# A change to a kernel

A Trainium2 kernel in Tile. Each change is traced through the code before it is run; then its result is given, and at the end why.

## The inputs

From the reference program:

~~~python
D_MODEL = 1024
BATCH = 1
SEQ = 512
DEPTH = 2
N_EVEN = (DEPTH + 1) // 2
N_ODD = DEPTH // 2
D_PLE = 256
D_FF = 4 * D_MODEL
DN_ALPHA = (2.0 * DEPTH) ** 0.25
DN_BETA = (8.0 * DEPTH) ** -0.25
LN_EPS = 1e-5
NEG = -1e30
A_HEADS = 4
A_DH = D_MODEL // 8
A_W = A_HEADS * A_DH
A_CONV = 4
A_CHUNK = 64
B_HEADS = 8
B_DH = 64
B_W = B_HEADS * B_DH
B_KV = 2
B_HPG = B_HEADS // B_KV
B_KVW = B_KV * B_DH
B_CMP_LEN = 32
B_CMP_STRIDE = 16
B_CMP_HID = 128
B_SEL_BLK = 64
B_SEL_N = 16
B_WIN = 512
B_QBLK = 64
C_HEADS = 8
C_DN = 128
C_DR = 64
C_DV = 128
C_QL = 512
C_KVL = 256
C_IDX_HEADS = 8
C_IDX_DH = 64
C_IDX_DR = 32
C_TOPK = 256
C_QBLK = 128
ROPE_BASE = 10000.0
EVEN_SIZES = (A_W, A_W, A_W, A_W, A_HEADS, A_HEADS, B_W, B_KVW, B_KVW, B_KVW, B_KVW, B_KVW, B_KVW, 3 * B_HEADS)
ODD_SIZES = (C_QL, C_KVL, C_DR, C_IDX_DH, C_IDX_HEADS)
D_MIX = D_MODEL
HG_HEADS = 4
HG_DK = 64
HG_DV = 64
HG_QK = HG_HEADS * HG_DK
HG_W = HG_HEADS * HG_DV
GD_HEADS = 4
GD_DK = 128
GD_DV = 128
def setup_inputs(seed=0):
    out = dict(first_inputs(seed))
    for name, value in second_inputs(seed + 1).items():
        if name != "x":
            out[name + "_2"] = value
    return out
def setup_inputs(seed=0):
    import zlib
    import numpy as np
    out = dict(_drawn_inputs(seed))
    spreads = {}
    factors = {'e_a_i_b': 8.0,
     'e_a_norm': 8.0,
     'e_b_cmp_pos': 8.0,
     'e_b_cmp_w1': 4.584,
     'e_b_g_b': 8.0,
     'o_q_norm': 8.0,
     'o_kv_norm': 8.0,
     'o_w_iq': 3.028,
     'o_ik_g': 8.0,
     'o_ik_b': 8.0,
     'norm_ffn1_2': 4.694,
     'norm_mix_2': 2.804,
     'hg_norm_w_2': 8.0,
     'gd_norm_w_2': 5.548,
     'rg_br_2': 8.0,
     'rg_bi_2': 5.247,
     'norm_ffn2_2': 6.059,
     'norm_final_2': 2.823}
    for name, (base, spread) in spreads.items():
        noise = np.random.default_rng([zlib.crc32(name.encode()), seed]).standard_normal(out[name].shape)
        drawn = base * np.exp(spread * noise) if base else spread * noise
        out[name] = jnp.asarray(drawn.astype(out[name].dtype))
    for name, factor in factors.items():
        out[name] = (out[name] * factor).astype(out[name].dtype)
    return out
~~~

## The kernel

This version passes the check below. Parts that the changes do not touch are left out, as marked.

~~~python
import math
from contextlib import ExitStack
import numpy as np
import concourse.bass as bass
from concourse import mybir
F32 = mybir.dt.float32
F32R = mybir.dt.float32r
I32 = mybir.dt.int32
AF = mybir.ActivationFunctionType
OP = mybir.AluOpType
AX = mybir.AxisListType
PSUM = bass.MemoryType.PSUM
T = 512
D = 1024
KD = 8
DFF1 = 4096
DFF2 = 2816
CH = 512
NCH = 1104
NCOL = 332
NROW = 168
LOOK = 3
NEG = -1e30
ALPHA = (2.0 * 2) ** 0.25
LN_EPS = 1e-5
EPS = 1e-6
C_ID, C_U, C_NEG, C_LV, C_CMA, C_CM1, C_INV = 0, 128, 256, 384, 1408, 1536, 1664
C_N = 1712
def constants():
    c = np.zeros((128, C_N), np.float32)
    i = np.arange(128)
    c[:, C_ID:C_ID + 128] = np.eye(128)
    c[:, C_U:C_U + 128] = i[:, None] <= i[None, :]
    c[:, C_NEG:C_NEG + 128] = np.where(i[None, :] > i[:, None], NEG, 0.0)
    for l in range(7):
# ... lines 36 to 42 stand in the diff
        c[:, C_CMA + 32 * q:C_CMA + 32 * q + 32] = np.where(ok, 0.0, NEG)
        c[:, C_CM1 + 32 * q:C_CM1 + 32 * q + 32] = ok
    for o, d in ((0, 64), (32, 32)):
        inv = np.float32(10000.0) ** (-np.arange(0, d, 2, dtype=np.float32) / np.float32(d))
        c[:, C_INV + o:C_INV + o + d // 2] = inv[None, :].astype(np.float32)
    return c
HT = ([("kz%d%d" % (b, g), 1) for b in range(2) for g in range(2)] + [("bq%d" % c, 1) for c in range(4)] + [("aq%d" % c, 1) for c in range(8)]
      + [("so%d" % c, 1) for c in range(4)] + [("n_p", 8), ("VA", 4)],
      [("CQHL", 8), ("TMP", 8), ("QN", 8), ("QRF", 4), ("ZI", 4)])
class Parts:
    def __init__(self, parts):
        self.parts = parts
    def __getitem__(self, i):
        return self.parts[i[1]]
class K:
    def __init__(self, tc, ap, inp):
        self.tc, self.nc, self.ap, self.inp = tc, tc.nc, ap, inp
        self.es = ExitStack()
        self.wall = np.zeros((NCH, 128, CH), np.float32)
        self.cols_a = np.zeros((128, NCOL), np.float32)
        self.rows_a = np.zeros((1, NROW), np.float32)
        self.ncol = 0
        self.nrow = 0
        self.wpos = 0
        self.wemit = 0
        self.look = LOOK
        self.wt = {}
    def pool(self, name, bufs, **k):
        return self.es.enter_context(self.tc.tile_pool(name=name, bufs=bufs, **k))
    def wfill(self, upto, pin=lambda i: i):
        nc = self.nc
        while self.wemit < min(upto, NCH):
# ... lines 75 to 80 left out
            pin(nc.vector.tensor_tensor(out=lo, in0=raw, in1=hi.bitcast(F32), op=OP.subtract))
# ... lines 82 to 96 left out
    def cols(self, v):
        v = np.asarray(v, np.float32)
        if v.ndim == 1:
            v = v.reshape(-1, 128).T if v.size % 128 == 0 else np.pad(v, (0, 128 - v.size))[:, None]
# ... lines 101 to 106 left out
    def rows(self, pool, v, name):
        v = np.asarray(v, np.float32).reshape(-1)
# ... lines 109 to 113 left out
        a = self.ap['rows']
# ... lines 115 to 120 left out
    def bank(self, tag):
        return self.p_ps[tag].tile([128, 512], F32, name="p" + tag)
# ... lines 123 to 126 left out
    def fms(self, xh, xl, ws, order=None):
        n = ws[0].shape[0] // 128
        pss = [self.dps() for _ in ws]
        order = order or list(range(n))
        for j, k in enumerate(order):
# ... lines 132 to 137 left out
        for ps in pss:
# ... lines 139 to 141 left out
    def tm(self, xh, xl, w):
        n, N = w.shape[0] // 128, w.shape[1]
        pss = [self.bank(z) for z in "ddds"]
        for k in range(n):
            wh, wl = self.w(w[k * 128:(k + 1) * 128])
            for i in range(4):
                s = slice(i * 128, i * 128 + 128)
                self.mm3(pss[i][:, :N], xh[:, k, s], xl[:, k, s], wh, wl, k == 0, k == n - 1)
        return pss
    def rowb(self, out, col):
        self.nc.tensor.matmul(out, col.to_broadcast([128, 128]), self.ID, start=True, stop=True)
# ... lines 153 to 159 left out
    def weave(self, *items):
        live = [[g, n, 0] for g, n in items]
        while live:
            live.sort(key=lambda e: e[2] / e[1])
            for e in live:
                try:
                    r = next(e[0])
                except StopIteration:
                    live.remove(e)
                    break
                if r is not False:
                    e[2] += 1
                    break
            else:
                raise RuntimeError("nothing can go on")
# ... lines 175 to 179 left out
    def conv(self, t, ps, rb, cw, half, bias=None):
# ... lines 181 to 183 left out
        if rb is None:
            nc.scalar.activation(pad[:, 4:], ps, AF.Copy, scale=half)
        else:
            nc.vector.scalar_tensor_tensor(out=pad[:, 4:], in0=ps, scalar=half, in1=rb, op0=OP.mult, op1=OP.mult)
        if bias is None:
            nc.scalar.activation(t, pad[:, 4:4 + T], AF.Copy, scale=cw[:, 3:4])
# ... lines 190 to 195 left out
        t.matmul(ps, ah, bh, start=first, stop=False)
        t.matmul(ps, ah, bl, start=False, stop=False)
        t.matmul(ps, al, bh, start=False, stop=last)
    def fm(self, xh, xl, w, tag="d"):
        ps = self.bank(tag)
        n = w.shape[0] // 128
        w = np.pad(w, ((0, 0), (0, 128 - w.shape[1])))
# ... lines 203 to 206 left out
    def split(self, hi, lo, src):
        self.nc.scalar.activation(hi, src, AF.Copy)
        self.nc.vector.tensor_tensor(out=lo, in0=src, in1=hi.bitcast(F32), op=OP.subtract)
    def tr(self, out, src, kp=128):
        self.nc.tensor.transpose(out, src, self.ID[:kp, :kp])
    def rsqrt(self, pool, v, n, name):
        nc = self.nc
        y = pool.tile([128, n], F32, name=name + "y")
        nc.vector.tensor_scalar(y.bitcast(I32), v.bitcast(I32), -0.5, float(0x5f3759df), op0=OP.mult, op1=OP.add)
# ... lines 216 to 245 left out
    def ln_begin(self, acc, alpha):
# ... lines 247 to 249 left out
        sh = self.p_x.tile([128, T], F32, name="rb")
        nc.scalar.activation(sh, pm, AF.Copy, scale=2.0)
        nc.vector.scalar_tensor_tensor(out=acc, in0=sh, scalar=-4.0, in1=acc, op0=OP.mult, op1=OP.add)
        for c in (4, 5, 6, 7, 0, 1, 2, 3):
            if c >= 4 and alpha is not None:
                nc.vector.scalar_tensor_tensor(out=X[:, c], in0=X[:, c], scalar=alpha, in1=sh, op0=OP.mult, op1=OP.subtract)
            else:
                nc.vector.tensor_tensor(out=X[:, c], in0=X[:, c], in1=sh, op=OP.subtract)
# ... lines 258 to 269 left out
    def resid_norm(self, pss, alpha, g, b, fill):
# ... lines 271 to 273 left out
        for c, ps in enumerate(pss):
            if c < 4 and alpha is not None:
# ... lines 276 to 280 left out
            elif c < 7:
# ... lines 282 to 284 left out
            elif 3 < c < 7:
# ... lines 286 to 292 left out
        sl = [slice(i * 128, (i + 1) * 128) for i in range(4)]
        def total(out, a):
            for i, s in enumerate(sl):
# ... lines 296 to 310 left out
        pin(nc.vector.scalar_tensor_tensor(out=v, in0=pv[:, 0:4], scalar=LN_EPS, in1=v, op0=OP.add, op1=OP.subtract))
# ... lines 312 to 318 left out
        sub = lambda e, c: e.tensor_tensor(out=X[:, c], in0=X[:, c], in1=nb, op=OP.subtract)
# ... lines 320 to 328 left out
        XH, XL = self.xhl()
        def mul(c):
            z = X[:, c] if c > 1 else self.p_wk.tile([128, T], F32, name="t0")
            pin(nc.vector.tensor_tensor(out=z, in0=X[:, c], in1=rb if c else pr, op=OP.mult))
            pin(nc.scalar.activation(XH[:, c], z, AF.Identity, bias=b[:, c:c + 1], scale=g[:, c:c + 1]))
            if c > 1:
                pin(nc.scalar.activation(X[:, c], z, AF.Identity, bias=b[:, c:c + 1], scale=g[:, c:c + 1]))
# ... lines 336 to 341 left out
        def low(e, c):
            i = e.tensor_tensor(out=XL[:, c], in0=X[:, c], in1=XH[:, c].bitcast(F32), op=OP.subtract)
            if e is nc.vector:
# ... lines 345 to 369 left out
    def rms_begin(self, g):
        nc, X = self.nc, self.X
        XH, XL = self.xhl()
        acc = self.p_x.tile([128, T], F32, name="acc")
        for c in range(8):
            nc.scalar.activation(XH[:, c], X[:, c], AF.Copy, scale=g[:, c:c + 1])
            nc.vector.scalar_tensor_tensor(out=XL[:, c], in0=X[:, c], scalar=g[:, c:c + 1], in1=XH[:, c].bitcast(F32), op0=OP.mult, op1=OP.subtract)
# ... lines 377 to 393 left out
    def first_layer(self, i):
# ... lines 395 to 397 left out
        with ExitStack() as es:
            pool = es.enter_context(TP("mix"))
            if i == 0:
                XH, XL = self.xhl()
# ... lines 402 to 423 left out
            if self.ap.get('stop') == "mix%d" % i:
                for c, ps in enumerate(pss):
                    nc.vector.scalar_tensor_tensor(out=self.X[:, c], in0=self.X[:, c], scalar=ALPHA, in1=ps, op0=OP.mult, op1=OP.add)
                return self.stop("mix%d" % i)
            XH, XL = self.resid_norm(pss, ALPHA, self.cols(inp['ln1_g'][i]), self.cols(inp['ln1_b'][i]), ple)
# ... lines 429 to 431 left out
            for half in range(2):
# ... lines 433 to 438 left out
                for m, ps in enumerate(self.fm_seq(XH, XL, [w1[:, o + m * 128:o + (m + 1) * 128] for m in range(16)])):
# ... lines 440 to 445 left out
                if half == 0:
                    for c, ps in enumerate(pss):
                        nc.vector.scalar_tensor_tensor(out=self.X[:, c], in0=self.X[:, c], scalar=ALPHA, in1=ps, op0=OP.mult, op1=OP.add)
            XH, XL = self.resid_norm(pss, None, self.cols(inp['ln2_g'][i]), self.cols(inp['ln2_b'][i]), ple)
            assert not left
            for m, ps in enumerate(self.fm_seq(XH, XL, split8(inp['ple_gate_w'][i]))):
# ... lines 452 to 455 left out
            if i == 0:
                XH, XL = self.xhl()
# ... lines 458 to 461 left out
    def rope(self, wk, dst, x1, x2, c, s, nh, name):
        nc = self.nc
        sh = [128, nh, x1.shape[-1]]
        cb, sb = c[:, None, :].to_broadcast(sh), s[:, None, :].to_broadcast(sh)
        a, b = wk.tile(sh, F32, name=name + "a"), wk.tile(sh, F32, name=name + "b")
# ... lines 467 to 469 left out
        nc.vector.tensor_tensor(out=dst[:, :, 0:h], in0=a, in1=b, op=OP.subtract)
        a, b = wk.tile(sh, F32, name=name + "a"), wk.tile(sh, F32, name=name + "b")
# ... lines 472 to 474 left out
    def rope_tables(self, mp, wk):
        nc = self.nc
        pi32 = wk.tile([128, 4], I32, name="rt_p")
# ... lines 478 to 487 left out
        c2 = float(np.float32(np.round((two_pi - c1) * 2 ** 21) / 2 ** 21))
        c3 = float(np.float32(two_pi - c1 - c2))
        magic = 12582912.0
        for name, q, sh in (("cos", 0.25, math.pi / 2), ("sin", 0.0, 0.0)):
# ... lines 492 to 494 left out
            nc.vector.tensor_scalar(k, k, magic, None, op0=OP.subtract)
# ... lines 496 to 499 left out
            if sh:
                nc.vector.tensor_scalar(r, r, sh, None, op0=OP.add)
# ... lines 502 to 505 left out
    def ffn(self, i, n):
        nc, inp = self.nc, self.inp
        with ExitStack() as es:
# ... lines 509 to 517 left out
            for j, ps in enumerate(self.fm_seq(XH, XL, ws)):
# ... lines 519 to 533 left out
    def sum_sq(self, m):
        nc = self.nc
        if m == 0:
# ... lines 537 to 539 left out
            nc.scalar.activation(self.X[:, 0], self.X[:, 0], AF.Copy, scale=self.g[:, 0:1])
# ... lines 541 to 543 left out
        nc.scalar.activation(self.X[:, m], self.X[:, m], AF.Copy, scale=self.g[:, m:m + 1])
        if m < 7:
            nc.gpsimd.tensor_tensor(out=self.acc, in0=self.acc, in1=self.sq7, op=OP.add)
    def softplus(self, wk, x, out, n, name):
# ... lines 548 to 550 left out
        nc.scalar.activation(t, t, AF.Exp, scale=-1.0)
# ... lines 552 to 554 left out
        nc.vector.scalar_tensor_tensor(out=d, in0=u, scalar=-1.0, in1=t, op0=OP.add, op1=OP.subtract)
# ... lines 556 to 559 left out
        nc.vector.tensor_tensor(out=u, in0=u, in1=d, op=OP.subtract)
        nc.vector.scalar_tensor_tensor(out=out, in0=x, scalar=0.0, in1=u, op0=OP.max, op1=OP.add)
    def final(self):
        nc, X = self.nc, self.X
        pc = self.mps()
        for i in range(4):
            s = slice(i * 128, (i + 1) * 128)
# ... lines 567 to 573 left out
        for i in range(4):
            for b in range(2):
# ... lines 576 to 581 left out
                else:
                    nc.scalar.activation(o, pt, AF.Copy, scale=y[:, i:i + 1])
                (nc.scalar if n % 2 else nc.sync).dma_start(out=self.ap['out'][i * 128:(i + 1) * 128, b * 512:(b + 1) * 512], in_=o)
                n += 1
    def even_mixer(self, mp, XH, XL):
        nc, inp = self.nc, self.inp
        w = inp['e_w_in'][0]
        o_q, o_k, o_v, o_o, o_i, o_f, o_bq, o_kc, o_vc, o_ks, o_vs, o_kw, o_vw, o_g = np.cumsum(
# ... lines 590 to 609 left out
        with ExitStack() as es:
            c1 = es.enter_context(self.tc.tile_pool(name="ec1", bufs=1, reuse_waits="tile"))
            bg_r = self.rows(c1, inp['e_b_g_b'][0], "bg_r")
            ib, fb = self.cols(inp['e_a_i_b'][0]), self.cols(inp['e_a_f_b'][0])
            U2 = []
            p3 = self.fms(XH, XL, [cut(o, 128) for o in (o_kc, o_vc, o_ks)])
# ... lines 616 to 618 left out
            selected(0, p3[2])
            for j in range(2):
                ps = p3[j]
# ... lines 622 to 635 left out
            pss = self.tm(XH, XL, np.concatenate([cut(o_vs, 128), cut(o_vw, 128), cut(o_g, 24), cut(o_i, 4), cut(o_f, 4)], 1))
# ... lines 637 to 641 left out
            nc.scalar.activation(GT, GT, AF.Tanh, scale=0.5)
            nc.vector.tensor_scalar(GT, GT, 0.5, 0.5, op0=OP.mult, op1=OP.add)
            for j in range(2):
# ... lines 645 to 656 left out
                for g in range(2):
                    gs = slice(g * 64, g * 64 + 64)
# ... lines 659 to 674 left out
            nc.scalar.activation(ta, ta, AF.Exp, scale=-1.0)
            nc.scalar.activation(ta, ta, AF.Ln, bias=1.0)
            nc.vector.scalar_tensor_tensor(out=fr, in0=fr, scalar=0.0, in1=ta, op0=OP.min, op1=OP.subtract)
            nc.vector.tensor_tensor_scan(tb, fr, Z4, 0.0, op0=OP.add, op1=OP.add)
            nc.vector.tensor_tensor(out=ms, in0=ms, in1=tb, op=OP.subtract)
            nc.vector.tensor_tensor_scan(ta, ms, Z4, 0.0, op0=OP.max, op1=OP.max)
            nc.vector.scalar_tensor_tensor(out=tb, in0=tb, scalar=-1.0, in1=ta, op0=OP.mult, op1=OP.subtract)
            pc = self.bank("s")
            for i in range(4):
                qs = slice(i * 128, (i + 1) * 128)
# ... lines 685 to 688 left out
            nc.scalar.activation(fcol.rearrange("p a b -> p (a b)"), pc[:, 16:32], AF.Exp)
            nc.vector.tensor_scalar(rcol.rearrange("p a b -> p (a b)"), pc[:, 32:48], -1.0, None, op0=OP.mult)
            selected(1, self.fm(XH, XL, cut(o_kw, 128)))
            for c in range(4):
                ps = self.fm(XH, XL, np.concatenate([cut(o_bq + c * 64, 64), cut(o_bq + (c + 4) * 64, 64)], 1))
                nc.scalar.activation(BQ[c], ps, AF.Copy, scale=64 ** -0.5)
# ... lines 695 to 700 left out
        SO = [mp.tile([128, T], F32, name="so%d" % m) for m in range(4)]
        done = set()
        ngc = self.cols(inp['e_a_norm'][0])
        def dense():
            for h in range(4):
# ... lines 706 to 711 left out
                nc.scalar.activation(SO[h], ps, AF.Tanh, scale=0.5)
                done.add(h)
                yield
        with ExitStack() as es:
            wk = es.enter_context(self.tc.tile_pool(name="ewk", bufs=2, reuse_waits="tile"))
            self.weave((dense(), 17), (self.nsa(wk, mp, BQ, BH, K0, KZ, VSW, GT, KC, VC, NG, RES), 128),
                       (self.mlstm(wk, done, QK, VA, rcol, mcol, fcol, U, SO, ngc, RES), 35))
# ... lines 719 to 728 left out
    def mlstm(self, wk, done, QK, VA, rcol, mcol, fcol, U, SO, ngc, RES):
        nc = self.nc
        for h in range(4):
# ... lines 732 to 739 left out
            ST = wk.tile([128, 10, 128], F32, name="ml_s")
            off = [0, 4, 7, 9]
            for s in range(4):
                n = T - 128 * s
                st = ST[:, off[s]:off[s] + 4 - s].rearrange("p a b -> p (a b)")
# ... lines 745 to 749 left out
                nc.scalar.activation(W[:, :n], W[:, :n], AF.Exp)
# ... lines 751 to 757 left out
            for p in range(2):
                po = self.bank("t")
                for t in (2 * p, 2 * p + 1):
                    o = 256 * (t % 2)
                    for s in range(t + 1):
                        nc.tensor.matmul(po[:, o:o + 129], ST[:, off[s] + t - s], VA[:, s, h], start=s == 0, stop=s == t)
                ts = slice(2 * p, 2 * p + 2)
# ... lines 765 to 769 left out
                for t in (2 * p, 2 * p + 1):
                    o = 256 * (t % 2)
                    nc.scalar.activation(hc[:, t], po[:, o:o + 128], AF.Copy, scale=den[:, t:t + 1])
# ... lines 773 to 781 left out
            for t in range(4):
                nc.vector.tensor_scalar(hc[:, t], hc[:, t], mv[:, t, 0:1], y[:, t:t + 1], op0=OP.subtract, op1=OP.mult)
                self.tr(pt[:, t * 128:(t + 1) * 128], hc[:, t])
            nc.scalar.activation(RES[:, h], pt, AF.Copy, scale=ngc[:, h:h + 1])
            nc.vector.scalar_tensor_tensor(out=RES[:, h], in0=SO[h], scalar=1.0, in1=RES[:, h], op0=OP.add, op1=OP.mult)
            yield
    def nsa(self, wk, mp, BQ, BH, K0, KZ, VSW, GT, KC, VC, NG, RES):
# ... lines 789 to 795 left out
        def cmp_scores(i):
            qs = slice(i * 128, i * 128 + 128)
# ... lines 798 to 802 left out
            nc.vector.tensor_tensor(out=E, in0=pc[:, :256].rearrange("p (h m) -> p h m", h=8),
                                    in1=CMA[:, None, i * 32:i * 32 + 32].to_broadcast(S8), op=OP.add)
            mx = wk.tile([128, 8], F32, name="n_mx")
            nc.vector.tensor_reduce(out=mx, in_=E, axis=AX.X, op=OP.max)
            nc.vector.tensor_tensor(out=E, in0=E, in1=mx[:, :, None].to_broadcast(S8), op=OP.subtract)
            nc.scalar.activation(E, E, AF.Exp)
# ... lines 809 to 812 left out
            nc.gpsimd.tensor_tensor(out=E, in0=E, in1=CM1[:, None, i * 32:i * 32 + 32].to_broadcast(S8), op=OP.mult)
            nc.gpsimd.tensor_tensor(out=E, in0=E, in1=mx[:, :, None].to_broadcast(S8), op=OP.mult)
            return E
        def cmp_pv(i, E):
            po[i] = self.bank("o")
            for g in range(2):
# ... lines 819 to 823 left out
                o = slice(g * 64, g * 64 + 64)
                nc.tensor.matmul(po[i][o], VC[:, o], et, start=True, stop=False)
        def pv(u):
# ... lines 827 to 839 left out
            if b == 1 and g == 1:
                qs = slice(i * 128, i * 128 + 128)
                nc.scalar.activation(RES[:, 4:8, qs], po.pop(i).rearrange("p (c q) -> p c q", c=4), AF.Copy)
        n_unit = 0
        for i in range(4):
            qs = slice(i * 128, i * 128 + 128)
# ... lines 846 to 848 left out
            for b in range(2):
                for g in range(2):
# ... lines 851 to 853 left out
                    for c in range(4):
                        h = g * 4 + c
                        pS = self.bank("s")
                        gs = slice(g * 64, g * 64 + 64)
# ... lines 858 to 867 left out
                        nc.scalar.activation(Pt[:, :n], pS[:, :n], AF.Exp, bias=nm, accum_out=sm)
# ... lines 869 to 881 left out
    def odd_mixer_in(self, mp, wk, w, XH, XL):
# ... lines 883 to 898 left out
        ig = self.rows(mp, inp['o_ik_g'][0], "ig_r")
        ibr = self.rows(mp, inp['o_ik_b'][0], "ib_r")
# ... lines 901 to 903 left out
        def normed(src, n, vo, dim, gain, H, L):
# ... lines 905 to 907 left out
            for c in range(n):
# ... lines 909 to 911 left out
                nc.scalar.activation(H[:, c], pt, AF.Copy, scale=gain[:, c:c + 1])
                nc.vector.scalar_tensor_tensor(out=L[:, c], in0=pt, scalar=gain[:, c:c + 1], in1=H[:, c].bitcast(F32), op0=OP.mult, op1=OP.subtract)
        pA = self.tm(XH, XL, w[:, :512])
        for i in range(4):
            nc.scalar.activation(TMP[:, i], pA[i], AF.Copy)
            j = self.p_wk.tile([128, T], F32, name="t0")
            nc.scalar.activation(j, TMP[:, i], AF.Square, scale=512 ** -0.5, accum_out=vq[:, i:i + 1])
# ... lines 919 to 921 left out
        for i in range(4):
            nc.scalar.activation(CK[:, i], pB[i][:, :392], AF.Copy)
            j = self.p_wk.tile([128, T], F32, name="t0")
            nc.scalar.activation(j[:, :256], CK[:, i, :256], AF.Square, scale=1.0 / 16, accum_out=vq[:, 4 + i:5 + i])
# ... lines 926 to 956 left out
        for i in range(4):
            t = wk.tile([128, 64], F32, name="o_ik")
            nc.vector.tensor_scalar(t, CK[:, i, 320:384], mv[:, i, 0:1], yk[:, i:i + 1], op0=OP.subtract, op1=OP.mult)
# ... lines 960 to 972 left out
        for b in range(2):
            r = slice(b * 64, b * 64 + 64)
# ... lines 975 to 1006 left out
        def index():
            isc = {}
            def scores(i):
                n = 128 * (i + 1)
                isc[i] = mp.tile([128, n], F32, name="isc%d" % i)
                for h in range(8):
# ... lines 1013 to 1016 left out
                    nc.scalar.activation(r, r, AF.Copy, scale=WI[:, i, h:h + 1])
# ... lines 1018 to 1021 left out
            def top(i):
# ... lines 1023 to 1029 left out
                nc.vector.tensor_scalar(BM[i], rep, 1.0, 1e30, op0=OP.subtract, op1=OP.mult)
# ... lines 1031 to 1034 left out
        def attend():
# ... lines 1036 to 1038 left out
            sc = 192 ** -0.5
# ... lines 1040 to 1042 left out
            def pv(i, h, slot):
# ... lines 1044 to 1055 left out
                if hh == 3:
                    qs = slice(i * 128, (i + 1) * 128)
                    p3 = po.rearrange("p (a b) -> p a b", a=4)
                    self.split(Y[0][:, h - 3:h + 1, qs], Y[1][:, h - 3:h + 1, qs], p3)
            for i in range(4):
# ... lines 1061 to 1063 left out
                qs = slice(i * 128, (i + 1) * 128)
                for h in range(8):
# ... lines 1066 to 1076 left out
                    nc.vector.tensor_scalar(nm, nm, sc, None, op0=OP.mult)
# ... lines 1078 to 1081 left out
                    nc.scalar.activation(Pt[:, :n], pS[:, :n], AF.Exp, bias=nm, scale=sc, accum_out=sm)
                    nc.vector.reciprocal(sm, sm)
                    nc.scalar.activation(Pt[:, :n], Pt[:, :n], AF.Copy, scale=sm)
# ... lines 1085 to 1094 left out
                pv(*u)
        self.weave((queries(), 13), (index(), 65), (attend(), 32))
        return Y[0], Y[1], inp['o_w_out'][0], None
    def hybrid(self, l):
        nc, inp = self.nc, self.inp
        w = inp['w_in_2'][l]
        cs = np.cumsum([0, 256, 256, 256, 256, 512, 512, 512, 512, 4, 4, 256, 256])
        HQ, HF, HI, HG, GQ, GK, GV, GZ, GB, GA, RX, RG = [int(c) for c in cs[:12]]
        cut = lambda o, n: w[:, o:o + n]
        W = [128, 4, 128]
        with ExitStack() as es:
            mp = es.enter_context(self.tc.tile_pool(name="hyb%d" % l, bufs=1, reuse_waits="tile"))
            XH, XL, y, rb = self.rms_begin(self.cols(inp['norm_mix_2'][l]))
            U = self.cst(mp, C_U, 128, "U")
            LV = mp.tile([128, 8, 128], F32, name="LV")
            nc.sync.dma_start(out=LV.rearrange("p a b -> p (a b)"), in_=self.ap['cst'][:, C_LV:C_LV + 1024])
            RES = [mp.tile([128, T], F32, name="res%d" % j) for j in range(2)]
            gp = es.enter_context(self.tc.tile_pool(name="gdp%d" % l, bufs=1, reuse_waits="tile"))
            hp = es.enter_context(self.tc.tile_pool(name="hgp%d" % l, bufs=1, reuse_waits="tile"))
            wk = es.enter_context(self.tc.tile_pool(name="hwk%d" % l, bufs=2, reuse_waits="tile"))
            V = hp.tile([128, 4, 256], F32, name="h_v")
            ba = hp.tile([128, 4, 8], F32, name="ba")
            pss = self.tm(XH, XL, np.concatenate([cut(HI, 256), cut(GB, 4), cut(GA, 4)], 1))
            for i in range(4):
                nc.scalar.activation(V[:, i], pss[i][:, :256], AF.Copy, scale=y[:, i:i + 1])
                nc.vector.tensor_scalar(ba[:, i], pss[i][:, 256:264], y[:, i:i + 1], None, op0=OP.mult)
            gd = self.gd_gates(gp, hp, l, ba, U)
            hg = self.hg_project(hp, l, cut, XH, XL, rb, HQ, HF, HG)
            hgen = self.hg(hp, wk, l, hg + (V,), LV)
            def half(n):
                for _ in range(n):
# ... lines 1126 to 1132 stand in the diff
            wo = inp['w_out_2'][l]
            ya, yb = hp.tile([128, 2, T], F32R, name="r_tt"), hp.tile([128, 2, T], F32R, name="r_gt")
            pre = []
            for src, hi, lo in ((hg[3][0], yb[:, 0], lambda: yb[:, 1]), (RES[0], ya[:, 0], lambda: hp.tile([128, T], F32R, name="h_g0")),
                                (RES[1], ya[:, 1], lambda: mp.tile([128, T], F32R, name="res0"))):
                nc.scalar.activation(hi, src, AF.Copy)
                lo = lo()
                nc.vector.tensor_tensor(out=lo, in0=src, in1=hi.bitcast(F32), op=OP.subtract)
                pre.append((hi, lo))
            def early():
                for m in range(8):
                    ps = self.dps()
                    for j, k in enumerate((0, 6, 7)):
                        wh, wl = self.w(wo[k * 128:(k + 1) * 128, m * 128:(m + 1) * 128])
                        self.mm3(ps, wh, wl, pre[j][0], pre[j][1], j == 0, j == 2)
                    nc.vector.tensor_tensor(out=self.X[:, m], in0=ps, in1=self.X[:, m], op=OP.add)
                    yield
# ... lines 1150 to 1156 stand in the diff
            for h in range(4):
                self.split(YH[:, 1 + h], YL[:, 1 + h], gd['Z'][h])
            for m, ps in enumerate(self.fm_seq(YH, YL, [wo[128:768, m * 128:(m + 1) * 128] for m in range(8)])):
                nc.vector.tensor_tensor(out=self.X[:, m], in0=ps, in1=self.X[:, m], op=OP.add)
        return self.stop("hyb%d" % l)
    def gd_gates(self, gp, hp, l, ba, U):
        nc, inp = self.nc, self.inp
        g = {}
        dtr = self.rows(hp, inp['gd_dt_bias_2'][l], "dtr")
        alr = self.rows(hp, inp['gd_a_log_2'][l], "alr")
        f = lambda a: a.rearrange("p a b -> p (a b)")
        c4 = lambda n: gp.tile([128, 4, 4], F32, name="g_" + n)
        g['bt'], g['gl'], g['cum'], g['ec'], g['rq'] = [c4(n) for n in ("bt", "gl", "cum", "ec", "rq")]
        nc.scalar.activation(g['bt'], ba[:, :, 0:4], AF.Sigmoid)
        ax = hp.tile([128, 16], F32, name="g_ax")
        a3 = ax.rearrange("p (a b) -> p a b", a=4)
        nc.vector.tensor_tensor(out=a3, in0=ba[:, :, 4:8], in1=dtr[:, None, :].to_broadcast([128, 4, 4]), op=OP.add)
        sp = hp.tile([128, 16], F32, name="g_spo")
        self.softplus(hp, ax, sp, 16, "g_sp")
        nc.scalar.activation(alr, alr, AF.Exp)
        nc.vector.scalar_tensor_tensor(out=g['gl'], in0=sp.rearrange("p (a b) -> p a b", a=4), scalar=-1.0, in1=alr[:, None, :].to_broadcast([128, 4, 4]), op0=OP.mult, op1=OP.mult)
        pc = self.bank("t")
        nc.tensor.matmul(pc[:, :16], U, f(g['gl']), start=True, stop=True)
        nc.vector.tensor_copy(out=f(g['cum']), in_=pc[:, :16])
        nc.scalar.activation(g['ec'], g['cum'], AF.Exp)
        for n in ("Q", "KF", "KT", "VB"):
            g[n] = gp.tile([128, 4, T], F32, name="g_" + n)
        g['Z'] = [gp.tile([128, T], F32, name="g_z%d" % h) for h in range(4)]
        return g
    def gd_project(self, gp, wk, l, cut, XH, XL, rb, offs, g):
        nc, inp = self.nc, self.inp
# ... lines 1188 to 1196 left out
        def post(kind, h, t, sq):
# ... lines 1198 to 1209 left out
            if kind == "Q":
# ... lines 1211 to 1222 left out
        DL = {"KF": 3, "Q": 3, "V": 2}
        for h in range(4):
            for kind, o in (("KF", GK), ("Q", GQ), ("V", GV)):
# ... lines 1226 to 1228 left out
                t = g[kind][:, h] if kind != "V" else wk.tile([128, T], F32, name="h_e")
# ... lines 1230 to 1242 left out
    def gd(self, hp, wk, g, U, LV, nwc):
        nc = self.nc
        W = [128, 4, 128]
        bank = lambda t: self.bank(t).rearrange("p (h t) -> p h t", h=4)
        col = lambda a: a[:, :, None].to_broadcast(W)
        row = lambda a: a[:, None, :].to_broadcast(W)
# ... lines 1249 to 1255 left out
        cs = [slice(c * 128, (c + 1) * 128) for c in range(4)]
        for c in range(4):
            bt, cum = g['bt'][:, c], g['cum'][:, c]
            pc, pk, pq = bank("s"), bank("t"), bank("d")
            for h in range(4):
                nc.tensor.matmul(pc[:, h], g['gl'][:, c, h:h + 1].to_broadcast([128, 128]), U, start=True, stop=True)
# ... lines 1262 to 1264 left out
            for h in range(4):
                nc.tensor.matmul(pq[:, h], g['KF'][:, h, cs[c]], g['Q'][:, h, cs[c]], start=True, stop=True)
            dT = hp.tile(W, F32, name="g_dT")
            for h in range(4):
                nc.scalar.activation(dT[:, h], pc[:, h], AF.Relu, scale=-1.0, bias=cum[:, h:h + 1])
            nc.scalar.activation(dT, dT, AF.Exp, scale=-1.0)
            nc.vector.tensor_tensor(out=lc[:, c, 0], in0=pc[:, :, 127], in1=cum, op=OP.subtract)
            nc.vector.tensor_copy(out=lc[:, c, 1], in_=pc[:, :, 127])
            nc.scalar.activation(lc[:, c], lc[:, c], AF.Exp)
            if c:
                E = hp.tile(W, F32, name="g_E")
                nc.scalar.activation(E, pc, AF.Exp)
# ... lines 1277 to 1280 left out
            if c:
                nc.gpsimd.tensor_tensor(out=g['Q'][:, :, cs[c]], in0=g['Q'][:, :, cs[c]], in1=E, op=OP.mult)
            B = wk.tile(W, F32, name="g_B")
            nc.vector.tensor_tensor(out=B, in0=AT[c], in1=row(LV[:, 0]), op=OP.mult)
            nc.vector.tensor_tensor(out=Yt[c], in0=row(self.ID), in1=B, op=OP.subtract)
# ... lines 1286 to 1290 left out
        for lv in range(1, 7):
            m = 1 << lv
# ... lines 1293 to 1295 left out
            def second(c):
                z = zs[c]
                if lv < 6:
# ... lines 1299 to 1301 left out
                    nc.vector.tensor_tensor(out=part(Xt[c], 0), in0=part(Xt[c], 0), in1=part(px, 0), op=OP.subtract)
# ... lines 1303 to 1305 left out
                nc.vector.tensor_tensor(out=part(Yt[c], 1), in0=part(Yt[c], 1), in1=part(py, 1), op=OP.subtract)
            for c in range(4):
                B = wk.tile(W, F32, name="g_B")
                (nc.vector if c % 2 else nc.gpsimd).tensor_tensor(out=B, in0=AT[c], in1=row(LV[:, lv]), op=OP.mult)
# ... lines 1310 to 1345 left out
        for c in range(4):
            vn = Xt[c]
            if c:
                pv = bank("s")
                for h in range(4):
                    nc.tensor.matmul(pv[:, h], AT[c][:, h], S[:, h], start=True, stop=True)
                nc.vector.tensor_tensor(out=vn, in0=vn, in1=pv, op=OP.subtract)
            Sn = S
            if c < 3:
                pS = bank("t")
                for h in range(4):
                    nc.tensor.matmul(pS[:, h], g['KT'][:, h, cs[c]], vn[:, h], start=True, stop=True)
                Sn = wk.tile(W, F32, name="g_S")
                if c:
                    for h in range(4):
                        nc.vector.scalar_tensor_tensor(out=Sn[:, h], in0=S[:, h], scalar=lc[:, c, 1, h:h + 1], in1=pS[:, h], op0=OP.mult, op1=OP.add)
                else:
                    nc.scalar.activation(Sn, pS, AF.Copy)
            po = bank("d")
            for h in range(4):
                if c:
                    nc.tensor.matmul(po[:, h], g['Q'][:, h, cs[c]], S[:, h], start=True, stop=False)
                nc.tensor.matmul(po[:, h], sT[c][:, h], vn[:, h], start=c == 0, stop=True)
            S = Sn
            o = g['VB'][:, :, cs[c]]
            nc.vector.tensor_tensor(out=o, in0=po, in1=col(g['rq'][:, c]), op=OP.mult)
            sq = hp.tile(W, F32, name="g_dT")
            nc.scalar.activation(sq, o, AF.Square, scale=128 ** -0.5)
            sc = ss[:, c]
            nc.vector.tensor_reduce(out=sc, in_=sq, axis=AX.X, op=OP.add)
            nc.vector.tensor_scalar(sc, sc, EPS, None, op0=OP.add)
            yo = self.rsqrt(wk, sc, 4, "g_yo")
            nc.vector.tensor_tensor(out=o, in0=o, in1=col(yo), op=OP.mult)
            if c:
                out(c - 1)
            yield
# ... lines 1382 to 1388 stand in the diff
            a, b = self.cols(inp['hg_lb_2'][0]), self.cols(inp['hg_lb_2'][1])
            lb = hp.tile([128, 2], F32, name="h_lb")
            nc.vector.tensor_tensor(out=lb, in0=b, in1=a, op=OP.subtract)
            nc.scalar.activation(lb, lb, AF.Sigmoid)
            om = hp.tile([128, 2], F32, name="h_om")
            nc.vector.tensor_scalar(om, lb, -1.0, 1.0, op0=OP.mult, op1=OP.add)
        Q, KK, CU, G = [], [], [], []
        for c in range(2):
            ps = self.fm(XH, XL, cut(HF + c * 128, 128))
            x = hp.tile([128, T], F32, name="h_c%d" % c)
            nc.vector.tensor_tensor(out=x, in0=ps, in1=rb, op=OP.mult)
            nc.scalar.activation(x, x, AF.Sigmoid)
            if l == 1:
                nc.vector.tensor_scalar(x, x, om[:, c:c + 1], lb[:, c:c + 1], op0=OP.mult, op1=OP.add)
            k = hp.tile([128, T], F32, name="h_k%d" % c)
            nc.vector.tensor_scalar(k, x, -1.0, 1.0, op0=OP.mult, op1=OP.add)
            nc.vector.tensor_scalar(x, x, 2.0 ** -64, None, op0=OP.max)
            KK.append(k)
            CU.append(x)
        for c in range(2):
            lf = self.p_wk.tile([128, T], F32, name="t0")
            nc.scalar.activation(lf, CU[c], AF.Ln)
            nc.vector.tensor_tensor_scan(CU[c], RM.rearrange("p a b -> p (a b)"), lf, 0.0, op0=OP.mult, op1=OP.add)
        for o, out, n in ((HQ, Q, "q"), (HG, G, "g")):
            for c in range(2):
                ps = self.fm(XH, XL, cut(o + c * 128, 128))
                q = hp.tile([128, T], F32, name="h_%s%d" % (n, c))
                nc.vector.scalar_tensor_tensor(out=q, in0=ps, scalar=0.5, in1=rb, op0=OP.mult, op1=OP.mult)
                self.silu(q)
                out.append(q)
        return Q, KK, CU, G
    def hg(self, hp, wk, l, g, LV):
        nc = self.nc
        Q, KK, CU, G, V = g
        sc = 64 ** -0.5
# ... lines 1424 to 1471 stand in the diff
            e = wk.tile([128, T], F32, name="h_e")
            nc.vector.tensor_tensor(out=e.rearrange("p (a b) -> p a b", a=4), in0=tot.to_broadcast([128, 4, 128]), in1=cu3, op=OP.subtract)
            nc.scalar.activation(e, e, AF.Exp)
            ka = wk.tile([128, T], F32, name="h_kk")
            nc.gpsimd.tensor_tensor(out=ka, in0=KK[c], in1=e, op=OP.mult)
            et = wk.tile([128, 4], F32, name="h_et")
            nc.scalar.activation(et, tot.rearrange("p a b -> p (a b)"), AF.Exp)
            kb = wk.tile([128, 128], F32, name="h_kb")
            nc.vector.tensor_scalar(kb, ka[:, 0:128], et[:, 1:2], None, op0=OP.mult)
            e = wk.tile([128, T], F32, name="h_e")
            nc.scalar.activation(e, CU[c], AF.Exp)
            z = qz(e)
            nc.vector.tensor_copy(out=z[:, 0:128], in_=z[:, 384:512])
            nc.vector.tensor_scalar(z[:, 384:512], z[:, 384:512], et[:, 2:3], None, op0=OP.mult)
            yield
            for b in range(2):
                r = rows[b]
                p1, p2 = self.bank("o"), self.bank("d")
                nc.tensor.matmul(p1[:, 0:128], ka[r, 0:128], z[r, 128:256], start=True, stop=True)
                nc.tensor.matmul(p1[:, 128:384], kb[r], z[r, 256:512], start=True, stop=True)
                nc.tensor.matmul(p2[:, 0:256], ka[r, 128:256], z[r, 256:512], start=True, stop=True)
                nc.tensor.matmul(p2[:, 256:384], ka[r, 256:384], z[r, 0:128], start=True, stop=True)
                nc.scalar.activation(SO[b][:, 0:3].rearrange("p a b -> p (a b)"), p1[:, 0:384], AF.Copy)
                nc.scalar.activation(SO[b][:, 3:6].rearrange("p a b -> p (a b)"), p2[:, 0:384], AF.Copy)
            yield
            po = self.bank("o")
            for t in range(4):
                for b in range(2):
                    o = t * 128 + b * 64
                    hs = slice((2 * c + b) * 64, (2 * c + b) * 64 + 64)
                    for s in range(t + 1):
                        a = ST[b][:, t] if s == t else SO[b][:, off[s, t]]
                        nc.tensor.matmul(po[:, o:o + 64], a, V[:, s, hs], start=s == 0, stop=s == t)
            yield
            O = hp.tile([128, 8, 64], F32, name="h_O")
            nc.scalar.activation(O.rearrange("p a b -> p (a b)"), po, AF.Copy)
            sq = wk.tile([128, 8, 64], F32, name="h_e")
            nc.gpsimd.tensor_tensor(out=sq, in0=O, in1=O, op=OP.mult)
            ss = wk.tile([128, 8], F32, name="h_ss")
            nc.vector.tensor_reduce(out=ss, in_=sq, axis=AX.X, op=OP.add)
            nc.vector.tensor_scalar(ss, ss, 1.0 / 64, EPS, op0=OP.mult, op1=OP.add)
            yo = self.rsqrt(wk, ss, 8, "h_yo")
            nc.gpsimd.tensor_tensor(out=O, in0=O, in1=yo[:, :, None].to_broadcast([128, 8, 64]), op=OP.mult)
            yield
            pt = self.bank("t")
            for t in range(4):
                self.tr(pt[:, t * 128:(t + 1) * 128], O[:, 2 * t:2 * t + 2].rearrange("p h d -> p (h d)"))
            nc.vector.scalar_tensor_tensor(out=G[c], in0=pt, scalar=nwc, in1=G[c], op0=OP.mult, op1=OP.mult)
            yield
    def rg(self, hp, wk, l, cut, XH, XL, rb, offs, gd, res):
        nc, inp = self.nc, self.inp
        RX, RG, GZ = offs
        WB = hp.tile([128, 2, 2, 128], F32, name="g_dT")
        nc.sync.dma_start(out=WB, in_=self.ap['rgw'][l])
        lam = self.cols(inp['rg_lambda_2'][l])
        nl = hp.tile([128, 2], F32, name="r_nl")
        nc.vector.tensor_scalar(nl, lam, -1.0, None, op0=OP.mult)
        spl = hp.tile([128, 2], F32, name="r_spl")
        self.softplus(hp, nl, spl, 2, "r_sp")
        s8 = hp.tile([128, 2], F32, name="r_s8")
        nc.vector.tensor_scalar(s8, spl, 8.0, None, op0=OP.mult)
        n8 = hp.tile([128, 2], F32, name="r_n8")
        nc.vector.tensor_scalar(n8, spl, -8.0, None, op0=OP.mult)
        cw, cb = inp['rg_conv_w_2'][l], self.cols(inp['rg_conv_b_2'][l])
        br, bi = self.cols(inp['rg_br_2'][l]), self.cols(inp['rg_bi_2'][l])
        TT = hp.tile([128, 2, T], F32, name="r_tt")
# ... lines 1538 to 1542 left out
        def gates(c):
# ... lines 1544 to 1552 left out
            nc.scalar.activation(TT[:, c], r, AF.Tanh, scale=s8[:, c:c + 1])
# ... lines 1554 to 1571 left out
        for c in range(2):
            nc.scalar.activation(A[c], A[c], AF.Exp, scale=n8[:, c:c + 1])
# ... lines 1574 to 1607 left out
def layout(inp):
    x = np.asarray(inp['x'], np.float32).reshape(T, D)
    p = np.asarray(inp['p'], np.float32).reshape(2, T, 256)
    fmaj = lambda a: np.ascontiguousarray(a.T.reshape(a.shape[1] // 128, 128, T).transpose(1, 0, 2))
    d = {'xT': fmaj(x), 'pT': np.stack([fmaj(p[0]), fmaj(p[1])]), 'cst': constants()}
    w1 = np.asarray(inp['e_b_cmp_w1'])[0]
    d['cw1'] = np.ascontiguousarray(w1.reshape(2, 16, 128, 128).transpose(0, 2, 1, 3))
    d['cw2'] = np.ascontiguousarray(np.asarray(inp['e_b_cmp_w2'])[0])
    rgw = np.zeros((2, 128, 2, 2, 128), np.float32)
    for l in range(2):
        for j, n in enumerate(('rg_wr_2', 'rg_wi_2')):
            for b in range(4):
                o = 64 * (b % 2)
                rgw[l, o:o + 64, b // 2, j, o:o + 64] = np.asarray(inp[n])[l, b]
    d['rgw'] = rgw
    d['pos'] = np.ascontiguousarray(np.asarray(inp['positions']).reshape(4, 128).T.astype(np.int32))
    return d
def build(nc, tile_mod, inp, stop=None, skip=False):
    inp = {k: np.asarray(v) for k, v in inp.items()}
# ... lines 1627 to 1630 left out
    shapes['rows'] = ((1, NROW), F32)
# ... lines 1632 to 1638 left out
    arrays.update(wall=k.wall, cols=k.cols_a, rows=k.rows_a)
    return {"in_%s_dram" % n: a for n, a in arrays.items()}, k
def kernel(**inputs):
# ... lines 1642 to 1645 left out
    arrays, _ = build(nc, _tile, inputs)
    r = _run(nc, [arrays], core_ids=[0])
    return r.results[0]["out_0_dram"].reshape(1, T, D)
~~~

## The check

Each version is built for the chip and then run in the instruction-level simulator with its race detector on. The run must end, and the outputs must be finite and agree with the reference within bounds. A version can fail by a data race, a semaphore race, a deadlock, NaN or inf, wrong values, a read of memory that it has not written, or a refusal by the build. The simulator fills memory that was never written with NaN and refuses most reads of bytes that still belong to an earlier tile. Tile gives a tile its slot at its first write; tiles of one tag take their slots in the order in which the code first writes them, while other ready work may be reordered; a deadlock over slots is found when the kernel is built. The race detector takes semaphore waits and drains, with what follows from them, as order. Queue order serves between TensorE's matmuls and transposes, except in the row-tile case below; on another engine it does not order a compute instruction's write after an earlier compute instruction's read, whatever the distance. It also counts as data races, when nothing orders them, two engines on one PSUM bank and 32-partition quadrant, reads included; two matmuls from different row tiles of one tiling mode into one bank and quadrant; and two Pool instructions in which different Q7 cores both read or both write the same 16 partitions, the cores being counted from each operand's start partition. A wait on an engine's compute instruction covers its earlier compute instructions. Most reads of SBUF or PSUM bytes last written under another tensor's name are refused, padding included.

## Change 1, to the kernel above

~~~diff
--- before.py
+++ after.py
@@ -36,7 +36,7 @@
         m = 1 << l
         same = (i[:, None] // (2 * m)) == (i[None, :] // (2 * m))
         c[:, C_LV + 128 * l:C_LV + 128 * l + 128] = same & ((i[:, None] // m) % 2 == 0) & ((i[None, :] // m) % 2 == 1)
-    c[:, C_LV + 896:C_LV + 1024] = np.eye(128)
+    c[:, C_LV + 896:C_LV + 1024] = (i[:, None] // 4 == i[None, :] // 4) & (i[:, None] <= i[None, :])
     for q in range(4):
         ok = np.zeros((128, 32), bool)
         ok[:, :31] = (np.arange(31)[None, :] * 16 + 31) <= (q * 128 + i)[:, None]
@@ -1126,7 +1126,7 @@
                     yield next(hgen)
             take = lambda gen, n: (next(gen) for _ in range(n))
             gproj = self.gd_project(gp, wk, l, cut, XH, XL, rb, (GQ, GK, GV), gd)
-            self.weave((take(gproj, 12), 12), (take(hgen, 20), 20))
+            self.weave((take(gproj, 12), 12), (take(hgen, 16), 16))
             rg = self.rg(hp, wk, l, cut, XH, XL, rb, (RX, RG, GZ), gd, RES)
             for it in (rg, gproj, rg, gproj, hgen, rg, gproj, rg, gproj, rg, rg, rg, rg):
                 next(it, None)
@@ -1150,7 +1150,7 @@
             nwc = self.cols(inp['gd_norm_w_2'][l])
             g, e = self.gd(hp, wk, gd, U, LV, nwc), early()
             self.weave((take(g, 8), 8), (take(hgen, 3), 5), (take(e, 4), 4))
-            self.weave((take(g, 34), 34), (take(hgen, 14), 14))
+            self.weave((take(g, 34), 34), (take(hgen, 10), 10))
             self.weave((g, 5), (e, 4), (hgen, 5))
             YH, YL = self.xhl()
             self.split(YH[:, 0], YL[:, 0], hg[3][1])
@@ -1382,7 +1382,7 @@
         out(3)
     def hg_project(self, hp, l, cut, XH, XL, rb, HQ, HF, HG):
         nc, inp = self.nc, self.inp
-        RM = hp.tile([128, 4, 128], F32, name="h_rm")
+        RM = hp.tile([128, T], F32, name="h_rm").rearrange("p (a b) -> p a b", a=4)
         nc.gpsimd.memset(RM, 1.0)
         nc.gpsimd.memset(RM[:, :, 0:1], 0.0)
         if l == 1:
@@ -1424,48 +1424,64 @@
         nwc = self.cols(np.tile(self.inp['hg_norm_w_2'][l], 2))
         rows = [slice(0, 64), slice(64, 128)]
         off = {(0, 1): 0, (0, 2): 1, (0, 3): 2, (1, 2): 3, (1, 3): 4, (2, 3): 5}
+        ST = [hp.tile([128, 4, 128], F32, name="h_st%d" % b) for b in range(2)]
+        KP = [hp.tile([128, T], F32, name=n) for n in ("h_rm", "h_kp")]
+        for t in ST + KP:
+            nc.gpsimd.memset(t, 0.0)
         for c in range(2):
-            ST = [hp.tile([128, 4, 128], F32, name="h_st%d" % b) for b in range(2)]
             SO = [hp.tile([128, 6, 128], F32, name="h_so%d" % b) for b in range(2)]
             def qz(e):
                 z = wk.tile([128, T], F32, name="h_z")
-                if e is None:
-                    nc.vector.tensor_scalar(z, Q[c], sc, None, op0=OP.mult)
-                else:
-                    nc.vector.scalar_tensor_tensor(out=z, in0=Q[c], scalar=sc, in1=e, op0=OP.mult, op1=OP.mult)
+                nc.vector.scalar_tensor_tensor(out=z, in0=Q[c], scalar=sc, in1=e, op0=OP.mult, op1=OP.mult)
                 return z
-            for lv in range(7, -1, -1):
-                if lv == 7:
-                    z, kk = qz(None), KK[c]
-                else:
-                    m = 1 << lv
-                    e = wk.tile([128, T], F32, name="h_e")
-                    cv = CU[c].rearrange("p (n s m) -> p n s m", s=2, m=m)
-                    ev = e.rearrange("p (n s m) -> p n s m", s=2, m=m)
-                    mid = cv[:, :, 0, m - 1:m].to_broadcast([128, T // (2 * m), m])
-                    nc.gpsimd.tensor_tensor(out=ev[:, :, 1], in0=cv[:, :, 1], in1=mid, op=OP.subtract)
-                    nc.gpsimd.tensor_tensor(out=ev[:, :, 0], in0=mid, in1=cv[:, :, 0], op=OP.subtract)
-                    nc.scalar.activation(e, e, AF.Exp)
-                    z = qz(e)
-                    kk = wk.tile([128, T], F32, name="h_kk")
-                    nc.gpsimd.tensor_tensor(out=kk, in0=KK[c], in1=e, op=OP.mult)
+            c4 = CU[c].rearrange("p (n j) -> p n j", j=4)
+            mid = wk.tile([128, 128], F32, name="h_kb")
+            nc.gpsimd.tensor_tensor(out=mid, in0=c4[:, :, 0], in1=c4[:, :, 3], op=OP.add)
+            e, ei = wk.tile([128, T], F32, name="h_e"), wk.tile([128, T], F32, name="h_kk")
+            nc.vector.scalar_tensor_tensor(out=e.rearrange("p (n j) -> p n j", j=4), in0=mid[:, :, None].to_broadcast([128, 128, 4]), scalar=0.5, in1=c4,
+                                           op0=OP.mult, op1=OP.subtract)
+            nc.scalar.activation(ei, e, AF.Exp)
+            nc.scalar.activation(e, e, AF.Exp, scale=-1.0)
+            z = qz(e)
+            nc.gpsimd.tensor_tensor(out=ei, in0=KK[c], in1=ei, op=OP.mult)
+            yield
+            ps = [self.bank("d") for _ in rows]
+            for i in range(4):
+                s = slice(i * 128, (i + 1) * 128)
+                for b, r in enumerate(rows):
+                    nc.tensor.matmul(ps[b][:, s], ei[r, s], z[r, s], start=True, stop=True)
+            for b in range(2):
+                nc.vector.copy_predicated(ST[b], LV[:, 7, None, :].to_broadcast([128, 4, 128]).bitcast(I32), ps[b].rearrange("p (a b) -> p a b", a=4))
+            yield
+            for lv in range(6, 1, -1):
+                m = 1 << lv
+                e = wk.tile([128, T], F32, name="h_e")
+                halves = lambda a: a.rearrange("p (n s m) -> p n s m", s=2, m=m)
+                cv, ev = halves(CU[c]), halves(e)
+                mid = cv[:, :, 0, m - 1:m].to_broadcast([128, T // (2 * m), m])
+                nc.gpsimd.tensor_tensor(out=ev[:, :, 1], in0=cv[:, :, 1], in1=mid, op=OP.subtract)
+                nc.gpsimd.tensor_tensor(out=ev[:, :, 0], in0=mid, in1=cv[:, :, 0], op=OP.subtract)
+                nc.scalar.activation(e, e, AF.Exp)
+                z = wk.tile([128, T], F32, name="h_z")
+                nc.vector.scalar_tensor_tensor(out=z[:, :256].rearrange("p (n m) -> p n m", m=m), in0=halves(Q[c])[:, :, 1], scalar=sc, in1=ev[:, :, 1], op0=OP.mult, op1=OP.mult)
+                kk = KP[lv % 2]
+                kd = kk[:, :256].rearrange("p (n m) -> p n m", m=m) if lv >= 5 else halves(kk)[:, :, 0]
+                nc.gpsimd.tensor_tensor(out=kd, in0=halves(KK[c])[:, :, 0], in1=ev[:, :, 0], op=OP.mult)
                 yield
+                M = 64 if lv >= 5 else 128
+                ps = [self.bank("d") for _ in rows]
+                for i in range(4):
+                    for b, r in enumerate(rows):
+                        nc.tensor.matmul(ps[b][:M, i * 64:(i + 1) * 64], kk[r, i * M:(i + 1) * M], z[r, i * 64:(i + 1) * 64], start=True, stop=True)
                 for b in range(2):
-                    r = rows[b]
-                    ps = self.bank("d")
-                    for i in range(4):
-                        s = slice(i * 128, (i + 1) * 128)
-                        nc.tensor.matmul(ps[:, s], kk[r, s], z[r, s], start=True, stop=True)
-                    p3 = ps.rearrange("p (a b) -> p a b", a=4)
-                    mk = LV[:, lv, None, :].to_broadcast([128, 4, 128])
-                    if lv == 7:
-                        nc.vector.tensor_tensor(out=ST[b], in0=p3, in1=mk, op=OP.mult)
-                    elif lv >= 5:
-                        m = 1 << lv
-                        for o in range(0, 128, 2 * m):
-                            nc.scalar.activation(ST[b][o:o + m, :, o + m:o + 2 * m], p3[o:o + m, :, o + m:o + 2 * m], AF.Copy)
+                    if lv >= 5:
+                        p3 = ps[b][:, :256].rearrange("p (a b) -> p a b", a=4)
+                        for j in range(64 // m):
+                            o = j * 2 * m
+                            nc.scalar.activation(ST[b][o:o + m, :, o + m:o + 2 * m], p3[j * m:(j + 1) * m, :, j * m:(j + 1) * m], AF.Copy)
                     else:
-                        nc.vector.copy_predicated(ST[b], mk.bitcast(I32), p3)
+                        mk = halves(LV[:, lv])[:, None, :, 1].to_broadcast([128, 4, 64 // m, m])
+                        nc.vector.copy_predicated(ST[b].rearrange("p a (n s m) -> p a n s m", s=2, m=m)[:, :, :, 1], mk.bitcast(I32), ps[b][:, :256].rearrange("p (a n m) -> p a n m", a=4, m=m))
                 yield
             cu3 = CU[c].rearrange("p (a b) -> p a b", a=4)
             tot = cu3[:, :, 127:128]
~~~

### Trace

1. The hunks in order.
- Constants: level 7 of `LV` turns from the identity into a 4×4 block upper-triangular mask.
- First weave: `take(hgen, 20)` becomes 16.
- Later weave: `take(hgen, 14)` becomes 10.
- `RM`: tag `h_rm` in `hp` (bufs 1) becomes `[128, T]`, viewed 3-D.
- `hg`: `ST` is hoisted out of the `c` loop. New `KP` uses tags `h_rm` and `h_kp`, with GpSimd memsets. A new 4-wide diagonal stage uses tags `h_kb`, `h_e`, `h_kk`, `h_z` and two `d` banks. Levels 6..2 use compact operands, and PSUM-to-`ST` copies with new partition slices.

2. Yield counts. Per `c`, the old code had 8·2 + 5 tail yields; the tail shows six `yield` lines on recount, so 22 old and 2 + 5·2 + 6 = 18 new. The totals are 44 and 36. Old takes: 20 + 1 + 3 + 14 = 38, leaving 6. New takes: 16 + 1 + 3 + 10 = 30, leaving 6. In both versions the first weave stops two yields short of the end of `c = 0` (20 of 22, 16 of 18), and `take(hgen, 3)` ends at c=1 step 2. `G[0]` is finished at yield 18, while `pre` reads `hg[3][0]` before `take(hgen, 3)`, after only 17 printed steps. The old code has the same offset, 21 of 22, so further steps sit in lines left out (inside `rg` or `half`). The offset to the end of `c = 0` is unchanged.

3. `RM` and `KP[0]`. Both are `[128, 512]` f32 under tag `h_rm`. The last read of `RM` is `tensor_tensor_scan(CU[c], RM..., ...)` in `hg_project`, traced before `hgen` starts, so the slot frees and the memset of `KP[0]` follows it. `h_kp` adds 2 KiB per partition; the total cannot be formed from the printed lines.

4. Other users of `LV[:, 7]`: `gd` reads `LV[:, 0]` and `LV[:, lv]` for 1..6 and takes `self.ID` for the identity. Tags `h_st0/1` might be reused in the omitted lines 1249 to 1255 of `gd`; those lines are left out.

5. Diagonal stage, values. `mid = c0 + c3`, `e = 0.5·mid − cu`, `ei = k·exp(e)`, `z = q·sc·exp(−e)`. The product is k_s q_t exp(cu_t − cu_s), right for s ≤ t in one block of 4. Can it overflow? Each log term is at least ln 2^-64 = −44.4, so |e| ≤ 1.5·44.4 = 66.5 and exp(e) ≤ 8e28, finite. Off-block products could reach exp(133), past f32, only with gates at the clamp for several steps on both sides. The mask of `copy_predicated` only keeps those entries out of `ST`. Levels 1, 0 and the old identity together cover exactly the new mask.

6. PSUM row tiles. `rows[0]` and `rows[1]` are different row tiles. `ps = [self.bank("d") for _ in rows]` gives each its own live tile, and `tm` holds four `d` banks at once, so two fit and never share a bank.

7. Levels, shapes. At lv 6 (m 64, M 64, `KP[0]`): `kk[:, :256]` holds 4 first halves of 64, the output is `ps[b][:64, i*64:...]`, and j = 0 copies `p3[0:64, :, 0:64]` into `ST[0:64, :, 64:128]`. Correct.
At lv 5 (m 32, `KP[1]`): 8 halves of 32; block i owns columns i·64..i·64+63. j = 0 copies `p3[0:32, :, 0:32]` into `ST[0:32, :, 32:64]`. j = 1 copies `p3[32:64, :, 32:64]` into `ST[64:96, :, 96:128]`: input starts at partition 32, output at 64. Both starts are multiples of 32 with 32 partitions. The Trainium skill, page "VectorE: DVE Perf Modes", treats input and output start quadrants separately and names a refusal only for unequal SBUF inputs of listed VectorE ops. For a ScalarE copy with shifted output the Trainium skill does not say. The values moved are the right ones; legality stays open as a risk.

8. Levels 4, 3, 2 (M 128). `kk[r, i*128:(i+1)*128]` is read whole, but only first halves are rewritten. The rest holds memset zeros or stale products from an earlier level or from `c = 0`: written under the same name and finite, since those exponents are ≤ 0. Stale columns give PSUM rows in second halves, where the mask row condition `(i // m) % 2 == 0` is false, so they are dropped. `z[:, :256]` holds second halves, 64 per block; column (n, j) maps to `ST` column n·2m + m + j, matching `halves(LV[:, lv])[:, None, :, 1]`. At lv 4, n = 4 and m = 16 give 64 columns. At lv 2, n = 16 and m = 4.

9. The new `copy_predicated` operands. Output `[128, 4, 64/m, m]` has steps 128, 2m, 1; the mask has steps 0, 2m, 1; the PSUM source is contiguous over `[:, :256]`, all written on 128 partitions. Three free dims fit the 4-D layout in the Trainium skill, page "SBUF — State Buffer", but how many dims this instruction's layout takes the Trainium skill does not say. The old call used two free dims, so a three-dim form is new. All starts are partition 0, and one input is in PSUM.

10. `ST` persistence. The lower triangle was zeroed by the lv 7 multiply; now the memset does it once. For `c = 1` every upper entry is rewritten: the 4-blocks plus levels 2..6 cover all s ≤ t. The writes for `c = 1` follow the `po` matmul reads of `c = 0` through tile dependencies.

11. GpSimd neighbours. The memsets and the `tensor_tensor` ops all span 128 partitions from partition 0, so each core stays on its own 16. `kd` overwrites `KP` after matmul reads two levels earlier, a cross-engine dependency on one tile that gets a wait. None touches PSUM.

12. Slots in `wk` (2 each). `mid` in `h_kb` dies after the `e` op. `ei` and `z` live across one yield, as `kk` and `z` did. `h_e` is shared with `gd_project`, and `e` dies before the yield. At most two are live per tag.

13. Weighing. The arithmetic, coverage and first writes close, and no certain fault appears. Possible ones, by order met: a build refusal over the three-dim `copy_predicated`, the shifted ScalarE copy or 2 KiB more SBUF; a slot cycle over the longer-lived `h_st` tiles; overflow in the diagonal stage. The riskiest new access is the whole-block read of `KP` and the masked `ST`, closed by `nc.gpsimd.memset(t, 0.0)`. The forecast is a pass.

Verdict before the run: it passes the check (chance of passing: 62 in 100).

### Result

The version passed the check.

## Why change 1 passed

A near version failed with a data race:

~~~text
PsumBankConflict: PSUM bank conflict (core 0): PE WRITE(pd_15794) and the earlier PE WRITE(pd_15794) both use PSUM bank 1, partitions 0-31, and nothing orders them: the earlier instruction is PE instruction #7981 and engine PE is only synchronized with PE instructions through #7932. PSUM collision: two Tensor Engine matmuls from different row tiles (stationary operands at SBUF partitions 0 and 64, tiling mode 64x64) write the same PSUM bank quadrant (partitions 0-63 and 0-63) without ordering. The PE array runs different row tiles of one tiling mode concurrently; on trn2 this is NRT error 1004 (PSUM_COLLISION) at 4 or more fp32 columns per matmul and silently wrong sums at 1-2 columns.
[cut]
~~~

From that version to this one (the hunks that bear on the fault; 3 others are left out):

~~~diff
--- before.py
+++ after.py
@@ -1471,18 +1470,17 @@
                 yield
                 M = 64 if lv >= 5 else 128
-                ps = self.bank("d")
+                ps = [self.bank("d") for _ in rows]
+                for i in range(4):
+                    for b, r in enumerate(rows):
+                        nc.tensor.matmul(ps[b][:M, i * 64:(i + 1) * 64], kk[r, i * M:(i + 1) * M], z[r, i * 64:(i + 1) * 64], start=True, stop=True)
                 for b in range(2):
-                    for i in range(4):
-                        o = b * 256 + i * 64
-                        nc.tensor.matmul(ps[:M, o:o + 64], kk[rows[b], i * M:(i + 1) * M], z[rows[b], i * 64:(i + 1) * 64], start=True, stop=True)
-                if lv >= 5:
-                    p3 = ps.rearrange("p (a b) -> p a b", a=8)
-                    for j in range(64 // m):
-                        o = j * 2 * m
-                        nc.scalar.activation(ST[o:o + m, :, o + m:o + 2 * m], p3[j * m:(j + 1) * m, :, j * m:(j + 1) * m], AF.Copy)
-                else:
-                    sh = [128, 8, 64 // m, m]
-                    mk = LV[:, lv].rearrange("p (n s m) -> p n s m", s=2, m=m)[:, None, :, 1].to_broadcast(sh)
-                    nc.vector.copy_predicated(ST.rearrange("p a (n s m) -> p a n s m", s=2, m=m)[:, :, :, 1], mk.bitcast(I32), ps.rearrange("p (a n m) -> p a n m", a=8, m=m))
+                    if lv >= 5:
+                        p3 = ps[b][:, :256].rearrange("p (a b) -> p a b", a=4)
+                        for j in range(64 // m):
+                            o = j * 2 * m
+                            nc.scalar.activation(ST[b][o:o + m, :, o + m:o + 2 * m], p3[j * m:(j + 1) * m, :, j * m:(j + 1) * m], AF.Copy)
+                    else:
+                        mk = halves(LV[:, lv])[:, None, :, 1].to_broadcast([128, 4, 64 // m, m])
+                        nc.vector.copy_predicated(ST[b].rearrange("p a (n s m) -> p a n s m", s=2, m=m)[:, :, :, 1], mk.bitcast(I32), ps[b][:, :256].rearrange("p (a n m) -> p a n m", a=4, m=m))
                 yield
             cu3 = CU[c].rearrange("p (a b) -> p a b", a=4)
~~~

The weakest place was PSUM in the compact level loop of `hg`. `rows = [slice(0, 64), slice(64, 128)]` puts the stationary operand `kk[r, ...]` at partition 0 or 64, two row tiles. With `M = 64` at levels 6 and 5, both write output partitions 0-63. The line `ps = [self.bank("d") for _ in rows]` gives each row tile its own live tile, and both stay live while the matmuls alternate over `b`, so they sit in different banks.

The near version took one `ps = self.bank("d")` and wrote `ps[:M, o:o + 64]` with `o = b * 256 + i * 64`: columns 0-255 for one row tile, 256-511 for the other, in one bank. Its message names the same tensor `pd_15794` twice, stationary operands at partitions 0 and 64, tiling mode 64x64 and partitions 0-63, which fits these matmuls at `M = 64`, likely level 6, the first met.

The rule is in the message and in the Trainium skill, page "PSUM — Partial Sum Buffer": different row tiles of one tiling mode may not write one bank and quadrant at once, queue order does not separate them, and disjoint columns do not help. At 64 columns per matmul that would be error 1004 on a chip (not run). The original loop was protected by taking `self.bank("d")` once per `b`.

The trace in hindsight. Step 6 decided it: one `d` tile per row tile. One detail of step 6 was false: `tm` takes `"ddds"`, three `d` banks and one `s` bank, not four `d` banks; two still fit. Step 2 miscounted: the tail of `hg` has five `yield` lines, not six, so a pass of `c` has 21 steps in the old code and 17 in the new (totals 42 and 34, leaving 4 in both). The first weave stops one step short of the end of `c = 0`, the single `hgen` step in the `for it in (...)` line finishes `G[0]` before `pre` reads it, `take(hgen, 3)` ends at step 3 of `c = 1`, and no further steps in left-out lines are needed; the conclusion that the offset is unchanged holds. Step 4 left the `h_st` tags to left-out lines; step 3 formed no space total. Step 13 ranked the whole-block read of `KP` as the riskiest access, while the near version shows that the bank split was the live danger. The pass settles, for the build and simulator only, the three-dim `copy_predicated`, the ScalarE copy from partition 32 to 64, the extra 2 KiB, the slot cycle and overflow in the diagonal stage for these inputs. Their behaviour on a chip is not run.

To carry over. When a change shrinks matmul outputs so that several fit one PSUM bank, check the start partition of each stationary operand: matmuls from different row tiles of one tiling mode may not write one bank quadrant without a wait or an explicit drain between them, even at disjoint columns; separate live PSUM tiles, as here, keep them apart.
